# A change to a kernel

A Trainium2 kernel in Tile. Each change is traced through the code before it is run; then its result is given, and at the end why.

## The inputs

From the reference program:

~~~python
D_MODEL = 1024
BATCH = 1
SEQ = 1024
DEPTH = 2
DEC_BATCH = 8
DEC_SEQ = 1
PAST_LEN = 4096
PAGE_SIZE = 128
D_POOL = D_MODEL // 4
POOL_WINDOWS = (2, 4, 8, 16)
N_POOL_GROUPS = 4
POOL_GC = D_POOL // N_POOL_GROUPS
POOL_BUF = 15
D_SGU = D_MODEL // 4
CHUNK = 128
N_SGU_GROUPS = 4
SGU_GC = D_SGU // N_SGU_GROUPS
HEAD_DIM = 64
N_HEADS = (D_MODEL // 2) // HEAD_DIM
N_KV_HEADS = 2
Q_PER_KV = N_HEADS // N_KV_HEADS
D_ATTN = N_HEADS * HEAD_DIM
D_KV = N_KV_HEADS * HEAD_DIM
WINDOW = 128
BLOCK = 128
ROPE_THETA = 10000.0
N_BRANCHES = 3
SPLIT_SIZES = (D_POOL, D_POOL, D_SGU, D_SGU, D_SGU, D_ATTN, D_KV, D_KV, D_ATTN, N_BRANCHES * D_MODEL)
D_IN = 2 * D_POOL + 3 * D_SGU + 2 * D_ATTN + 2 * D_KV + N_BRANCHES * D_MODEL
V_OFF = 2 * D_POOL + 3 * D_SGU + D_ATTN + D_KV
ALPHA = (2.0 * DEPTH) ** 0.25
BETA = (8.0 * DEPTH) ** -0.25
LN_EPS = 1e-5
NEG_INF = -1e30
kernel_name = "hybrid_pool_sgu_swa_decoder_step"
_drawn_inputs = setup_inputs
def setup_inputs(seed: int = 0) -> dict:
    key = jax.random.key(seed)
    ks = jax.random.split(key, 20)
    f32 = jnp.float32
    nrm = lambda k, s: jax.random.normal(k, s, dtype=f32)
    w_in = nrm(ks[5], (DEPTH, D_MODEL, D_IN)) * D_MODEL ** -0.5
    w_in = w_in.at[:, :, V_OFF:V_OFF + D_KV].multiply(BETA)
    return {
        "x_prompt": nrm(ks[0], (BATCH, SEQ, D_MODEL)),
        "x_sample": nrm(ks[1], (DEC_BATCH, DEC_SEQ, D_MODEL)),
        "state_pool": nrm(ks[2], (DEPTH, DEC_BATCH, POOL_BUF, D_POOL)),
        "cache_k_win": nrm(ks[3], (DEPTH, DEC_BATCH, WINDOW, N_KV_HEADS, HEAD_DIM)),
        "cache_v_win": nrm(ks[4], (DEPTH, DEC_BATCH, WINDOW, N_KV_HEADS, HEAD_DIM)),
        "w_in": w_in,
        "b_gate": 0.02 * nrm(ks[6], (DEPTH, N_BRANCHES, D_MODEL)),
        "pool_w": nrm(ks[7], (DEPTH, N_POOL_GROUPS, POOL_GC, POOL_GC)) * POOL_GC ** -0.5,
        "pool_scale": 1.0 + 0.1 * nrm(ks[8], (DEPTH, D_POOL)),
        "sgu_ln_g": 1.0 + 0.1 * nrm(ks[9], (DEPTH, D_SGU)),
        "sgu_ln_b": 0.02 * nrm(ks[10], (DEPTH, D_SGU)),
        "sgu_w": nrm(ks[11], (DEPTH, N_SGU_GROUPS, CHUNK, CHUNK)) * CHUNK ** -0.5,
        "sgu_b": 1.0 + 0.1 * nrm(ks[12], (DEPTH, N_SGU_GROUPS, CHUNK)),
        "attn_sinks": 0.5 * nrm(ks[13], (DEPTH, N_HEADS)),
        "w_proj_a": nrm(ks[14], (DEPTH, D_POOL, D_MODEL)) * D_POOL ** -0.5 * BETA,
        "w_proj_b": nrm(ks[15], (DEPTH, D_SGU, D_MODEL)) * D_SGU ** -0.5 * BETA,
        "w_proj_c": nrm(ks[16], (DEPTH, D_ATTN, D_MODEL)) * D_ATTN ** -0.5 * BETA,
        "w_out": nrm(ks[17], (DEPTH, D_MODEL, D_MODEL)) * D_MODEL ** -0.5 * BETA,
        "ln_g": 1.0 + 0.1 * nrm(ks[18], (DEPTH, D_MODEL)),
        "ln_b": 0.02 * nrm(ks[19], (DEPTH, D_MODEL)),
    }
def setup_inputs(seed=0):
    import zlib
    import numpy as np
    out = dict(_drawn_inputs(seed))
    spreads = {}
    factors = {'b_gate': 8.0,
     'pool_scale': 8.0,
     'sgu_ln_b': 2.739,
     'sgu_b': 7.159,
     'attn_sinks': 33.448,
     'w_proj_c': 4.652}
    for name, (base, spread) in spreads.items():
        noise = np.random.default_rng([zlib.crc32(name.encode()), seed]).standard_normal(out[name].shape)
        drawn = base * np.exp(spread * noise) if base else spread * noise
        out[name] = __import__('jax').numpy.asarray(drawn.astype(out[name].dtype))
    for name, factor in factors.items():
        out[name] = (out[name] * factor).astype(out[name].dtype)
    return out
~~~

## The kernel

This version passes the check below. Parts that the changes do not touch are left out, as marked.

~~~python
from collections import deque
from contextlib import ExitStack
import concourse.bass as bass
import concourse.tile as tile
from concourse import mybir
from concourse._compat import with_exitstack
F32 = mybir.dt.float32
F32R = mybir.dt.float32r
AF = mybir.ActivationFunctionType
ALU = mybir.AluOpType
AX = mybir.AxisListType
PSUM = bass.MemoryType.PSUM
DRAM = bass.MemoryType.DRAM
L = 2
HT = 516
S = 1024
NB = 8
NS = 8
T = S + NS
DM = 1024
SEGS = ((0, 384), (384, 384), (768, 264))
ALPHA = 4.0 ** 0.25
EPS = 1e-5
class Jobs:
    def __init__(self):
        self.tick = 0
        self.lists = [deque(), deque(), deque(), deque()]
        self.pace = 1.45
        self.at = {}
        self.free = 0
    def add(self, which, run, key=None, after=()):
        self.lists[which].append((run, key, after))
    def mark(self, key):
        self.at[key] = self.tick
    def _run(self, q):
        run, key, _ = q.popleft()
        pe = run()
        if key is not None:
            self.mark(key)
        return pe is not False
    def _ready(self, q):
        return q and all(k in self.at and self.tick >= self.at[k] + lag for k, lag in q[0][2])
    def pump(self):
        self.tick += 1
        self._pump()
        if self._ready(self.lists[3]):
            self._run(self.lists[3])
    def _pump(self):
        for i in (0, 2, 1):
            q = self.lists[i]
            while self._ready(q):
                if i == 1 and self.tick < self.free:
                    break
                if self._run(q):
                    if i == 1:
                        self.free = max(self.free, self.tick - 1) + self.pace
                    return
    def need(self, key):
        if key in self.at:
            return
        q = next(q for q in self.lists if any(j[1] == key for j in q))
        while key not in self.at:
            for k, _ in q[0][2]:
                self.need(k)
            self._run(q)
class Feed:
    def __init__(self, nc, new, items):
        self.nc, self.new, self.items, self.raw = nc, new, deque(items), deque()
    def stage(self, n=1):
        for _ in range(n):
            if self.items:
                src = self.items.popleft()
                c = src.free_size()
                t = self.new()[:, 0:c]
                self.nc.sync.dma_start(out=t, in_=src)
                self.raw.append(t)
def split(nc, h, lo, raw, eng=None):
    nc.scalar.activation(h, raw, AF.Copy)
    (eng or nc.vector).tensor_tensor(lo, raw, h.bitcast(F32), op=ALU.subtract)
@with_exitstack
def trunk_kernel(
    ctx: ExitStack,
    tc: tile.TileContext,
    xb, xs, xp, xst, wA, wB, wS, wP, wO, lcol, lrow, kcT, ck, cv, hist, ln, tab, c_a, c_b,
    y_o, ys_o, spp_o, kp_o, vp_o, sps_o, ks_o, vs_o, cv_o,
):
    nc = tc.nc
    V, A, G, PE, SP = nc.vector, nc.scalar, nc.gpsimd, nc.tensor, nc.sync
    const = ctx.enter_context(tc.tile_pool(name="const", bufs=1))
    lay = ctx.enter_context(tc.tile_pool(name="lay", bufs=1))
    big = ctx.enter_context(tc.tile_pool(name="big", bufs=1))
    wrp = ctx.enter_context(tc.tile_pool(name="wrp", bufs=6))
    stp = ctx.enter_context(tc.tile_pool(name="stp", bufs=3))
    wlp = ctx.enter_context(tc.tile_pool(name="wlp", bufs=4))
    whp = ctx.enter_context(tc.tile_pool(name="whp", bufs=4))
    w2 = ctx.enter_context(tc.tile_pool(name="w2", bufs=4))
    app = ctx.enter_context(tc.tile_pool(name="app", bufs=4))
    sm = ctx.enter_context(tc.tile_pool(name="sm", bufs=4))
    acc = ctx.enter_context(tc.tile_pool(name="acc", bufs=4, space=PSUM))
    att = ctx.enter_context(tc.tile_pool(name="att", bufs=4, space=PSUM))
    drm = ctx.enter_context(tc.tile_pool(name="drm", bufs=1, space=DRAM))
    ctx.enter_context(tc.manual_schedule())
    def t_acc():
        return acc.tile([128, 512], F32, tag="acc", name="acc")
    def t_two():
        return t_acc(), t_acc()
    def t_att():
        return att.tile([128, 512], F32, tag="att", name="att")
    def t_w2():
        return w2.tile([128, HT], F32, tag="w2", name="w2")
    def t_ap():
        return app.tile([128, HT], F32, tag="ap", name="ap")
    def t_st(dt=F32):
        return stp.tile([128, HT], dt, tag="st", name="st")
    def t_sm(n, name, bufs=4):
        return sm.tile([128, n], F32, tag=name, name=name, bufs=bufs)
    def t_u(s, shape, dt=F32, name="u"):
        return big.tile([128] + shape, dt, tag=s, name=f"{name}{s}")
    def t_p(dt=F32R, name="p"):
        return big.tile([128, 4, T], dt, tag="p", name=name)
    XH = big.tile([128, 8, T], F32R, name="XH")
    XL = big.tile([128, 8, T], F32R, name="XL")
    XS = big.tile([128, 8, 40], F32R, name="XS")
    x2d = [drm.tile([128, DM], F32, name=f"x2d{b}") for b in range(NB)]
    x2d.append(drm.tile([NS, DM], F32, name="x2ds"))
    vnd = drm.tile([128, NB, 256], F32, name="vnd")
    vnsd = drm.tile([NS, 256], F32, name="vnsd")
    gd = [[drm.tile([128, T], F32, name=f"gd{i}{d}") for d in range(8)] for i in range(3)]
    def row_bcast(src, n, parts=128):
        return bass.AP(tensor=src.tensor, offset=src.offset, ap=[[0, parts], [1, n]])
    def blk(b):
        return slice(b * 128, b * 128 + 128) if b < NB else slice(S, T)
    def rows(b):
        return 128 if b < NB else NS
    def order():
        for l in range(L):
# ... lines 137 to 146 left out
    feed = Feed(nc, lambda: wrp.tile([128, 512], F32, tag="wr", name="wr"), order())
    todo, ready, cur = deque(), deque(), {}
    def entry(raw, stage=0):
        n = raw.free_size()
        h = whp.tile([128, 512], F32R, tag="wh", name="wh")
        lo = wlp.tile([128, 512], F32R, tag="wl", name="wl")
        split(nc, h[:, 0:n], lo[:, 0:n], raw)
        ready.append((h, lo))
        feed.stage(stage)
    def prep(n=1):
        for _ in range(n):
            if todo:
                todo.popleft()()
    def plan(l):
        for _ in range(10):
            todo.append(lambda: entry(feed.raw.popleft(), 1))
        sums = {}
        def first(p):
            a11, a21, a22, a12 = [feed.raw[i] for i in range(4)]
            s1, s2 = t_st(), t_st()
            G.tensor_tensor(s1[:, 0:512], a21, a22, op=ALU.add)
            G.tensor_tensor(s2[:, 0:512], s1[:, 0:512], a11, op=ALU.subtract)
            sums[p] = [s1[:, 0:512], s2[:, 0:512]]
        def second(p):
            raws = [feed.raw.popleft() for _ in range(4)]
            a11, a21, a22, a12 = raws
            s4 = t_st()
            G.tensor_tensor(s4[:, 0:512], a12, sums[p][1], op=ALU.subtract)
            G.tensor_tensor(a21, a11, a21, op=ALU.subtract)
            sums[p] += [a21, s4[:, 0:512], a22, a12]
            entry(a11, 1)
        def a22(p):
            entry(sums[p][4], 2)
            if p < 17:
                first(p + 1)
        for p in range(18):
            if p == 0:
                todo.append(lambda: (first(0), second(0)))
            else:
                todo.append(lambda p=p: second(p))
            todo.append(lambda p=p: entry(sums[p][1]))
            todo.append(lambda p=p: entry(sums[p][5]))
            todo.append(lambda p=p: entry(sums[p][2], 1))
            todo.append(lambda p=p: entry(sums[p][0]))
            todo.append(lambda p=p: a22(p))
            todo.append(lambda p=p: entry(sums.pop(p)[3]))
        for d in range(8):
            for _ in range(2):
                todo.append(lambda: entry(feed.raw.popleft(), 1))
            if d >= 4:
                todo.append(lambda: cur["w0"].prep())
    class Slices:
        def __init__(self, slots, cols=512):
            self.h, self.lo, self.slots, self.cols = {}, {}, slots, cols
        def prep(self, n=1):
            for _ in range(n):
                k, c = len(self.h), self.cols
                if k < 8:
                    if len(self.slots) == 4 and k == 0:
                        self.p = t_p(name="slp")
                    t = self.p[:, k] if len(self.slots) == 4 and k < 4 else t_u(self.slots[k % len(self.slots)], [T], F32R, "sl")
                    self.h[k], self.lo[k] = t[:, 0:c], t[:, 512:512 + c]
                    split(nc, self.h[k], self.lo[k], feed.raw.popleft())
                    feed.stage()
    ident = const.tile([128, 128], F32, name="ident")
    cb = const.tile([128, 428], F32, name="cb")
    mask = cb[:, 0:384]
    rc = cb[:, 384:416].rearrange("p (j t) -> p j t", j=2)
    iw = cb[:, 416:420]
    dm = cb[0:64, 420:428]
    mhalf = const.tile([128, 1], F32, name="mhalf")
    LC = {}
    def load_layer(l):
        c = LC[l]
        t = lay.tile([128, 1055], F32, name="lcol")
        SP.dma_start(out=t, in_=lcol[l])
        c["v"], c["skr"] = t[:, 0:30], t[0:64, 1054:1055]
        c["bs"] = t[:, 30:286].rearrange("p (j t) -> p j t", j=2)
        c["bd"] = t[:, 286:542].rearrange("p (j t) -> p j t", j=2)
        c["wT"] = t[:, 542:1054].rearrange("p (g t) -> p g t", g=4)
    def load_rows(l):
        c = LC[l] = {}
        r = lay.tile([128, 520], F32, name="lrow")
        SP.dma_start(out=r, in_=row_bcast(lrow[l], 520))
        c["sg"], c["sb"], c["sk"] = r[:, 0:256], r[:, 256:512], r[:, 512:520]
    def prep_layer(l):
        c = LC[l]
        c["skn"] = lay.tile([128, 8], F32, name="skn")
        V.tensor_scalar(c["skn"], c["sk"], -1.0, None, op0=ALU.mult)
        c["skrn"] = lay.tile([64, 1], F32, name="skrn")
        V.tensor_scalar(c["skrn"], c["skr"], -1.0, None, op0=ALU.mult)
        c["h"] = lay.tile([128, 26], F32, name="halves")
        V.tensor_scalar(c["h"], c["v"][:, 0:26], 0.5, None, op0=ALU.mult)
        for g in range(4):
            G.affine_select(c["wT"][:, g, :], c["wT"][:, g, :], pattern=[[1, 128]], base=0,
                            channel_multiplier=-1, compare_op=ALU.is_ge, fill=0.0)
    def load_ln(l):
        c = LC[l]
        t = [t_ap()[:, 0:512] for _ in range(4)]
        c["lng"], c["lnb"] = t[0:2], t[2:4]
        for i, t in enumerate(c["lng"] + c["lnb"]):
            SP.dma_start(out=t, in_=row_bcast(ln[l, i * 512:i * 512 + 512], 512))
    def rstd_of(mv, n, eps):
        V.tensor_scalar(mv[:n, 1:2], mv[:n, 1:2], eps, None, op0=ALU.add)
        G.tensor_tensor(mv[:n, 1:2], mv[:n, 1:2], mhalf[:n], op=ALU.pow)
    def mm_rows(b, w, jobs, late=False):
        p, n = t_acc(), w.cols
        if b < NB:
            terms = [[(XH, w.h[k], k), (XH, w.lo[k], k), (XL, w.h[k], k)] for k in range(8)]
            if late:
                terms = [t[0:2] for t in terms] + [t[2:3] for t in terms]
            for i, t in enumerate(terms):
                for j, (x, c, k) in enumerate(t):
                    PE.matmul(p[:, 0:n], x[:, k, blk(b)], c, start=(i == 0 and j == 0),
                              stop=(i == len(terms) - 1 and j == len(t) - 1))
                if i % 2:
                    jobs.pump()
            return p
        for k in range(8):
            for j, c in enumerate((w.h[k], w.lo[k])):
                PE.matmul(p[0:40, 0:n], XS[:, k, :], c, start=(k == 0 and j == 0), stop=(k == 7 and j == 1))
            if k % 2:
                jobs.pump()
        t = t_w2()
        A.activation(t[0:NS, 0:n], p[32:32 + NS, 0:n], AF.Copy)
        V.tensor_tensor(t[0:NS, 0:n], t[0:NS, 0:n], p[0:NS, 0:n], op=ALU.add)
        return t[:, 0:n]
    def stack_sample():
        A.activation(XS[:, :, 0:NS], XH[:, :, S:T].bitcast(F32), AF.Copy)
        V.tensor_copy(XS[:, :, 32:32 + NS], XL[:, :, S:T].bitcast(F32))
    class Layer:
        def __init__(self, l):
            self.l, self.c, self.jobs = l, LC[l], Jobs()
            self.s, self.pt, self.res, self.rr, self.row, self.y = [{} for _ in range(6)]
            self.late, self.step, self.out = deque(), 0, []
            self.jobs.pace = 2.8
            self.kT = t_u("u10", [T], F32, "kT")
            self.v = t_u("u11", [NB, 128], F32, "v")
            self.vs = lay.tile([NS, 128], F32, name="vs")
        def a0(self, b, w, late=False):
            self.a0_post(b, mm_rows(b, w, self.jobs, late))
        def a0_post(self, b, p):
            l, n, c = self.l, rows(b), self.c
            v_dst = self.v[:, b, :] if b < NB else self.vs
            vn_dst = t_w2()[:, 0:256]
            A.activation(v_dst[:n], p[:n, 0:128], AF.Copy)
            sv = t_sm(8, "sv", 3)
            st, mv = sv[:, 0:6], sv[:, 6:8]
            V.bn_stats(st[:n], p[:n, 128:384])
            V.bn_aggr(mv[:n], st[:n])
            rstd_of(mv, n, EPS)
            vn = vn_dst[:n]
            V.scalar_tensor_tensor(vn, p[:n, 128:384], mv[:n, 0:1], c["sg"][:n], op0=ALU.subtract, op1=ALU.mult)
            V.scalar_tensor_tensor(vn, vn, mv[:n, 1:2], c["sb"][:n], op0=ALU.mult, op1=ALU.add)
            self.send()
            if b < NB:
                self.out.append((vnd[:, b], vn_dst))
            if b == NB - 1:
                self.out.append((vp_o[l], v_dst))
            elif b == NB:
                self.out += [(vs_o[l, :, 127, :], self.vs), (cv_o[l], vn), (vnsd, vn)]
        def send(self):
            for dst, src in self.out:
                SP.dma_start(out=dst, in_=src)
            self.out = []
        def load_tab(self):
            self.tab = [t_u(f"u{6 + i}", [T], F32, "tab") for i in range(2)]
            for i in range(2):
                SP.dma_start(out=self.tab[i], in_=tab[i])
        def rope(self, j):
            w = ready.popleft(), ready.popleft()
            cos, sin = self.tab
            for s in range(3):
                p, e, n = self.unit(w, s)
                if s < 2 and len(ready) < 2:
                    prep()
                if s == 1:
                    self.send()
                dst, t = (self.kT if j == 0 else self.ycr[:, j - 1, :])[:, e], t_w2()
                for a in range(0, 128, 32):
                    b = a ^ 32
                    A.activation(t[a:a + 32, 0:n], p[b:b + 32], AF.Copy)
                V.tensor_tensor(dst, p, cos[:, e], op=ALU.mult)
                V.tensor_tensor(t[:, 0:n], t[:, 0:n], sin[:, e], op=ALU.mult)
                V.tensor_tensor(dst, dst, t[:, 0:n], op=ALU.add)
            if j == 0:
                G.tensor_copy(self.ke[:, :, 128], self.kT[:, S:T])
                self.jobs.mark("k")
                self.jobs.add(0, self.keys_out, None, [("k", 16)])
        def keys_out(self):
            l, ps, t = self.l, t_att(), t_w2()
            PE.transpose(ps[:, 0:128], self.kT[:, S - 128:S], ident)
            PE.transpose(ps[:NS, 128:256], self.kT[:, S:T], ident)
            A.activation(t[:, 0:128], ps[:, 0:128], AF.Copy)
            A.activation(t[:NS, 128:256], ps[:NS, 128:256], AF.Copy)
            A.dma_start(out=kp_o[l], in_=t[:, 0:128])
            A.dma_start(out=ks_o[l, :, 127, :], in_=t[:NS, 128:256])
        def open_p(self):
            self.ycr = t_p(F32, "yc")
        def load_sample(self):
            l = self.l
            self.ke = t_u("u4", [NS, 129], F32, "ke")
            self.vc = t_u("u5", [NS, 128], F32, "vc")
            SP.dma_start(out=self.ke[:, :, 0:128], in_=kcT[l])
            SP.dma_start(out=self.vc, in_=cv[l].rearrange("b s d -> s b d"))
            for s_out, s_in in ((ks_o, ck), (vs_o, cv)):
                SP.dma_start(out=s_out[l, :, 0:127, :], in_=s_in[l, :, 1:128, :])
        def open_m(self):
            smp = t_u("u8", [960], F32, "smp")
            self.qz, self.ss = smp[:, 0:576], smp[:, 576:960]
            G.memset(self.qz, 0.0)
        def fill_q(self):
            qd = self.qz.rearrange("p (a b) -> p a b", b=72)
            for kv in range(2):
                h = kv * 64
                A.activation(qd[h:h + 64, :, kv * 4:kv * 4 + 4], self.ycr[h:h + 64, :, S:T].rearrange("p g b -> p b g"),
                             AF.Copy, scale=-0.125)
            return False
        def att_keys(self, n):
            if n == 0:
                ks = [t_u(f"u{4 + kv}", [1024], F32R, "ks") for kv in range(2)]
                self.ks = [t[:, 0:768].rearrange("p (a s t) -> p a s t", a=2, s=3) for t in ks]
                self.qs = [t[:, 768:1024].rearrange("p (g t) -> p g t", g=2) for t in ks]
            for kv in range(2):
                h, o, ks = kv * 64, 64 - kv * 64, self.ks[kv][:, :, n % 3]
                src = self.kT[h:h + 64, blk(n)]
                for r in (h, o):
                    G.tensor_copy(ks[r:r + 64, 0], src)
                for r in (h, o):
                    G.tensor_tensor(ks[r:r + 64, 1], src, ks[h:h + 64, 0].bitcast(F32), op=ALU.subtract)
            return False
        def att_query(self, q):
            n, p, kv = q
            h, o, qs = kv * 64, 64 - kv * 64, self.qs[kv]
            src = self.ycr[h:h + 64, 2 * p:2 * p + 2, blk(n)]
            A.activation(qs[h:h + 64], src, AF.Copy, scale=-0.125)
            V.scalar_tensor_tensor(qs[o:o + 64], src, -0.125, qs[h:h + 64].bitcast(F32), op0=ALU.mult, op1=ALU.subtract)
            return False
        def att_sides(self, n):
            if n == 0:
                return (0,)
            return (n - 1, n) if n % 3 else (n, n - 1)
        def two(self, t):
            return t[:, 0:2], t[:, 2:4]
# ... lines 391 to 413 left out
        def att_norm(self, q):
            st, nm, su = self.s[q]
            w = 256 if q[0] else 128
            V.tensor_tensor(su, su, nm, op=ALU.add)
            V.reciprocal(su, su)
            for i in range(2):
                o = st[:, i * 256:i * 256 + w]
                V.tensor_scalar(o, o, su[:, i:i + 1], None, op0=ALU.mult)
            return False
        def att_tr(self, q):
            st = self.s.pop(q)[0]
            ps = t_att()
            w = 512 if q[0] else 256
            for side in range(2 if q[0] else 1):
                for i in range(2):
                    o = (side * 2 + i) * 128
                    PE.transpose(ps[:, o:o + 128], st[:, i * 256 + side * 128:i * 256 + side * 128 + 128], ident)
            t = self.pt[q] = t_ap()
            A.activation(t[:, 0:w], ps[:, 0:w], AF.Copy)
# ... lines 433 to 446 left out
        def queue_att(self):
            J = self.jobs
            qs = [(n, p, kv) for n in range(NB) for p in range(2) for kv in range(2)]
            def keys(n):
                J.add(1, lambda: self.att_keys(n), ("K", n), [("k", 5)])
            def query(q):
                if 0 < q[0] < NB - 1 and q[1:] == (0, 1):
                    keys(q[0] + 1)
                J.add(1, lambda: self.att_query(q), ("Q", q), [("rope", 3)])
            def sc(q):
                J.add(1, lambda: self.att_scores(q), ("S", q), [(("Q", q), 1), (("K", 1), 4)])
            def norm(q):
                J.add(1, lambda: self.att_norm(q), ("N", q), [(("S", q), 2)])
            def tr(q):
                n, p, kv = q
                J.add(1, lambda: self.att_tr(q), ("T", q), [(("N", q), 4 if q == qs[0] else 1)])
            def pv(q):
                n, p, kv = q
                if kv:
                    J.add(1, lambda: self.att_pv(n, p), ("P", n, p), [(("T", q), 1)])
# ... lines 467 to 499 left out
        def sample_tr(self):
            ps = t_att()
            PE.transpose(ps[:, 0:64], self.ss[:64, 0:128], ident[:64, :64])
            PE.transpose(ps[:NS, 64:128], self.ss[:64, 136:144], ident[:64, :64])
            V.tensor_copy(self.ss[:, 256:320], ps[:, 0:64])
            V.tensor_copy(self.ss[:NS, 320:384], ps[:NS, 64:128])
        def sample_pv(self):
            ps = t_att()
            PE.matmul(ps[:, 0:64], self.vs, self.ss[:NS, 320:384], start=True, stop=False)
            for b in range(NS):
                PE.matmul(ps[:, b * 8:b * 8 + 8], self.vc[:, b, :], self.ss[:, 256 + b * 8:264 + b * 8],
                          start=False, stop=(b == 7))
            pv = ps[:, 0:64].rearrange("p (b k g) -> p k g b", b=NS, k=2)
            for kv in range(2):
                h = kv * 64
                V.tensor_copy(self.ycr[h:h + 64, :, S:T], pv[h:h + 64, kv])
        def queue_sample(self):
            J = self.jobs
            J.add(0, self.fill_q, "qz", [("rope", 5)])
            J.add(0, self.sample_scores, "ss", [("qz", 3)])
            J.add(0, self.sample_tr, "st", [("ss", 4)])
            J.add(0, self.sample_pv, "sp", [("st", 4)])
        def unit(self, w, s):
            o, n = SEGS[s]
            p = t_acc()
            for k in range(8):
                (h, lo), c = w[k // 4], slice(k % 4 * 128, k % 4 * 128 + 128)
                for j, (a, b) in enumerate(((h, XH), (h, XL), (lo, XH))):
                    PE.matmul(p[:, 0:n], a[:, c], b[:, k, o:o + n], start=(k == 0 and j == 0), stop=(k == 7 and j == 2))
                if k % 2:
                    self.jobs.pump()
            return p[:, 0:n], slice(o, o + n), n
        def silu2(self, p, n, dst):
            t = t_w2()
            A.activation(t[:, 0:n], p, AF.Tanh, scale=0.5)
            V.scalar_tensor_tensor(dst, t[:, 0:n], 1.0, p, op0=ALU.add, op1=ALU.mult)
        def out_of(self, O, c, q, s):
            o = q * HT + s * 258
            return O[c][:, o:o + 258]
        def pair_xa(self):
            self.xa = O = [t_u(f"u{6 + j}", [T], F32, "xa") for j in range(2)]
            def use(c, q, s, p):
                if (c, q) == (0, 0):
                    A.activation(self.out_of(O, c, q, s), p, AF.Copy)
            self.pair(use, O)
            t = t_ap()
            SP.dma_start(out=t[:, 0:256], in_=hist[self.l])
            self.st = t[:, 0:256].rearrange("p (j b s) -> p j b s", j=2, b=NS)
            for j in range(2):
                self.pool_sums(j)
        def pair_z(self, us):
            O = [t_u(u, [T], F32, "zy") for u in us]
            self.pair(lambda c, q, s, p: self.silu2(p, 258, self.out_of(O, c, q, s)), O)
            return O
        def queue_mix(self):
            J = self.jobs
            for i in range(2):
                for s in range(3):
                    J.add(2, lambda i=i, s=s: self.pool_mix(i, s), ("mix", i, s), [(("mix", i, s - 1), 1) if s else (("pool", i), 3)])
        def load_vn(self):
# ... lines 560 to 565 left out
            J = self.jobs
# ... lines 567 to 571 left out
        def pair_u(self):
            O = [t_u(f"u{4 + j}", [T], F32, "uu") for j in range(2)]
            def use(c, q, s, p):
                d = self.out_of(self.yb, c, q, s)
                V.scalar_tensor_tensor(d, p, 0.5, d, op0=ALU.mult, op1=ALU.mult)
            self.pair(use, O)
        def fold(self, eng, r, k1, k0):
            (a, ao), (b, bo) = k1, k0
            eng.tensor_tensor(r, XH[:, a, ao:ao + HT].bitcast(F32), XH[:, b, bo:bo + HT].bitcast(F32), op=ALU.subtract)
            eng.tensor_tensor(r, r, XL[:, a, ao:ao + HT].bitcast(F32), op=ALU.add)
            eng.tensor_tensor(r, r, XL[:, b, bo:bo + HT].bitcast(F32), op=ALU.subtract)
# ... lines 583 to 585 left out
            def place(n, k):
                if k % 2 == 0:
                    o = {2: (4, 6), 3: (8, 9), 4: (0, 2)}[n]
                    o = [(x + k // 2 * (2 if n == 3 else 1)) for x in o]
                    self.T[n, k] = [t_u(f"x{x}", [2, HT], F32R, f"T{n}") for x in o]
                return [t[:, k % 2] for t in self.T[n, k - k % 2]]
# ... lines 592 to 607 left out
            def parts(n, k):
                split(nc, *place(n, k), raw[n, k] if n == 2 else raw.pop((n, k)))
                return False
            prev, gap, lag = [("x", 1)], 1 + self.l, 4
            def S_(n, k, lag, *at):
                nonlocal prev
                J.add(3, lambda: sums(n, k), ("T", n, k), prev + list(at))
                prev = [(("T", n, k), lag)]
            def P_(n, k):
                nonlocal prev
                J.add(3, lambda: parts(n, k), ("TT", n, k), prev)
                prev = [(("TT", n, k), gap)]
# ... lines 620 to 638 left out
        def t1_parts(self):
            for k in range(4):
                def part(k=k):
                    split(nc, XH[:, k, HT:T], XL[:, k, HT:T], self.t1.pop((1, k)))
                    return False
                self.jobs.add(3, part, ("T1", k))
        def pool_sums(self, j):
# ... lines 646 to 648 left out
            X, Y = [t_u(f"u{4 + 6 * j + i}", [T], F32, "pxy") for i in range(2)]
            tiles, n, J = [X, Y], 0, self.jobs
            def first():
                G.tensor_tensor(X[:, 1:S], x[:, 1:S], x[:, 0:S - 1], op=ALU.add)
                G.tensor_copy(X[:, 0:1], x[:, 0:1])
                return False
            def double(a, b, sh):
                G.tensor_tensor(b[:, sh:S], a[:, sh:S], a[:, 0:S - sh], op=ALU.add)
                G.tensor_copy(b[:, 0:sh], a[:, 0:sh])
                return False
# ... lines 659 to 672 left out
        def pool_widen(self, j, cur, nxt, sh, a, b):
            V.scalar_tensor_tensor(nxt[:, a:b], cur[:, a - sh:b - sh], iw[:, 2 + j:3 + j], cur[:, a:b], op0=ALU.mult, op1=ALU.add)
            if a == sh:
                V.tensor_copy(nxt[:, 0:sh], cur[:, 0:sh])
            return False
        def pool_mean(self, j, pl, a, b):
            x = self.xa[j]
            if a == 16:
                V.tensor_tensor(pl[:, 0:16], pl[:, 0:16], rc[:, j, :], op=ALU.mult)
                V.tensor_tensor(x[:, 0:16], pl[:, 0:16], x[:, 0:16], op=ALU.subtract)
            V.scalar_tensor_tensor(x[:, a:b], pl[:, a:b], iw[:, j:j + 1], x[:, a:b], op0=ALU.mult, op1=ALU.subtract)
            return False
        def pool_sample(self, j):
            l, x = self.l, self.xa[j]
            ss = t_sm(NS, "pss", 1)
            for h in range(2):
                w = 2 ** (2 * j + h + 1)
                V.tensor_reduce(ss[h * 64:h * 64 + 64], self.st[h * 64:h * 64 + 64, j, :, 16 - w:16], axis=AX.X, op=ALU.add)
            V.scalar_tensor_tensor(x[:, S:T], ss, iw[:, j:j + 1], x[:, S:T], op0=ALU.mult, op1=ALU.subtract)
            A.dma_start(out=sps_o[l, :, j], in_=self.st[:, j, :, 1:16])
            return False
        def pool_mix(self, j, s):
            o, n = SEGS[s]
            ps = t_att()
            PE.matmul(ps[:, 0:n], self.c["bd"][:, j, :], self.xa[j][:, o:o + n], start=True, stop=True)
            d = self.ya[j][:, o:o + n]
            V.scalar_tensor_tensor(d, ps[:, 0:n], self.c["h"][:, 24 + j:25 + j], d, op0=ALU.mult, op1=ALU.mult)
        def sgu(self, c, half):
            ps = t_att()
            for i in range(4):
                b = half * 4 + i
                for gg in range(2):
                    g = 2 * c + gg
                    PE.matmul(ps[gg * 64:gg * 64 + 64, i * 128:i * 128 + 128], self.vn[b][:, g * 64:g * 64 + 64],
                              self.c["wT"][:, g, :], start=True, stop=True)
            t = t_w2()[:, 0:512]
            bb = self.c["bs"][:, c, :].rearrange("p (o t) -> p o t", o=1).to_broadcast([128, 4, 128])
            V.tensor_tensor(t.rearrange("p (o t) -> p o t", o=4), ps.rearrange("p (o t) -> p o t", o=4), bb, op=ALU.add)
            d = self.yb[c][:, half * 512:half * 512 + 512]
            V.tensor_tensor(d, d, t, op=ALU.mult)
        def sgu_sample(self, c):
            ps = t_att()
            PE.transpose(ps[:, 0:NS], self.vns[:, c * 128:c * 128 + 128], ident[:NS, :NS])
            t = t_sm(NS, "sgs", 1)
            vv = self.c["v"]
            V.tensor_scalar(t, ps[:, 0:NS], vv[:, 26 + c:27 + c], vv[:, 28 + c:29 + c], op0=ALU.mult, op1=ALU.add)
            d = self.yb[c][:, S:T]
            V.tensor_tensor(d, d, t, op=ALU.mult)
        def quarter(self, n, k):
            if n in (2, 3, 4):
                return [t[:, k % 2] for t in self.T[n, k - k % 2]]
            r, o = {11: (0, 0), 21: (4, 0), 22: (4, HT), 1: (0, HT)}[n]
            return XH[:, r + k, o:o + HT], XL[:, r + k, o:o + HT]
        def product(self, n, ps, first):
            h, lo = ready.popleft()
            for k in range(4):
                c = slice(k * 128, k * 128 + 128)
                xh, xl = self.quarter(n, k)
                for j, (a, b) in enumerate(((h, xh), (h, xl), (lo, xh))):
                    for s in range(2):
                        PE.matmul(ps[s][:, 0:258], a[:, c], b[:, s * 258:s * 258 + 258],
                                  start=(first and k == 0 and j == 0), stop=(k == 3 and j == 2),
                                  skip_group_check=not first)
                    if k * 3 + j in (3, 7):
                        self.jobs.pump()
                    elif k * 3 + j in (1, 5) and len(ready) < 3:
                        prep()
        def pair(self, use, O, extra={}):
            def part(c, q, s):
                o = q * HT + s * 258
                return O[c][:, o:o + 258]
            def add(c, q, a, b):
                for s in range(2):
                    V.tensor_tensor(part(c, q, s), part(*a, s), b[s][:, 0:258], op=ALU.add)
            def out(c, q, p=None):
                for s in range(2):
                    use(c, q, s, p[s][:, 0:258] if p else part(c, q, s))
            pump = self.jobs.pump
            A_, B_ = t_two(), t_two()
            self.product(11, A_, True)
# ... lines 753 to 770 left out
            C_ = t_two()
# ... lines 772 to 787 left out
        def gates(self, i, d, extra={}):
            O = [t_u(s, [T], F32, "g") for s in (("u8", "u9") if d % 4 else ("u6", "u7"))]
            def use(c, q, s, p):
                o = O[c][:, q * HT + s * 258:q * HT + s * 258 + 258]
                A.activation(o, p, AF.Tanh, bias=self.c["h"][:, i * 8 + d + c:i * 8 + d + c + 1], scale=0.5)
                if s and (c, q) in ((1, 0), (0, 1)):
                    A.dma_start(out=gd[i][d + c], in_=O[c])
            self.pair(use, O, extra)
        def gate_c(self, j, extra={}):
            O = [t_u(s, [T], F32, "z") for s in (("u6", "u7") if j else ("u4", "u5"))]
            def use(c, q, s, p):
                e = slice(q * HT + s * 258, q * HT + s * 258 + 258)
                t, o, y = t_w2()[:, 0:258], O[c][:, e], self.ycr[:, j + c, e]
                A.activation(t, p, AF.Tanh, scale=0.5)
                V.scalar_tensor_tensor(o, t, 1.0, p, op0=ALU.add, op1=ALU.mult)
                V.scalar_tensor_tensor(y, o, 0.5, y, op0=ALU.mult, op1=ALU.mult)
            self.pair(use, O, extra)
        def split_y(self, j, eng=None):
            h, lo = [t_u(f"x{4 + 2 * j + i}", [T], F32R, "yh") for i in range(2)]
            split(nc, h, lo, (self.ya + self.yb)[j], eng)
            self.y[j] = (h, lo)
        def split_c(self, g, eng=None):
            h, lo = t_u(f"x{g}", [T], F32R, "ych"), t_u(("u8", "u9", "u10", "u11")[g], [T], F32R, "ycl")
            split(nc, h, lo, self.ycr[:, g, :], eng)
            self.y[4 + g] = (h, lo)
        def open_gates(self):
            steps = [(0, 0), (1, 0), (0, 1), (1, 1), (2, 0), (2, 1)]
            self.steps = steps + [(i, d) for d in range(2, 8) for i in range(3)]
            rest = [x for x in self.steps if x[0]]
            self.slot = {x: 1 + n % 2 for n, x in enumerate(rest)}
            self.next = dict(zip(rest, rest[2:]))
            self.g = {}
        def gate(self, i, d):
            n = self.slot[i, d] if i else d % 2 * 3
            if n not in self.g:
                self.g[n] = t_u(("u4", "u5", "u6", "u7")[n], [T], F32, "gl")
            return self.g[n]
        def load_gate(self, i, d, q):
            if d < 8:
                e = slice(q * HT, q * HT + HT)
                SP.dma_start(out=self.gate(i, d)[:, e], in_=gd[i][d][:, e])
        def merged(self, d, q, m):
            e = slice(q * HT, q * HT + HT)
            split(nc, XH[:, d, e], XL[:, d, e], m)
            self.load_gate(0, d + 2, q)
        def project(self):
            for x, (i, d) in enumerate(self.steps):
                last = d == 7
                if i == 0 or i == 2:
                    w = ready.popleft()
                m, t = self.gate(0, d), self.gate(i, d)
                ks = ((0, 1), (2, 3), (4, 5, 6, 7))[i]
                for q in range(2):
                    ps = t_two() if q else (t_att(), t_att())
                    for k in ks:
                        (h, lo), c = w, slice(k % 4 * 128, k % 4 * 128 + 128)
                        yh, yl = self.y[k]
                        for j, (a, b) in enumerate(((h, yh), (h, yl), (lo, yh))):
                            for s in range(2):
                                o = q * HT + s * 258
                                PE.matmul(ps[s][:, 0:258], a[:, c], b[:, o:o + 258],
                                          start=(k == ks[0] and j == 0), stop=(k == ks[-1] and j == 2))
                    e = slice(q * HT, q * HT + HT)
                    for s in range(2):
                        g = t[:, q * HT + s * 258:q * HT + s * 258 + 258]
                        V.scalar_tensor_tensor(g, g, 1.0, ps[s][:, 0:258], op0=ALU.add, op1=ALU.mult)
                    if i:
                        (V if last else G).tensor_tensor(m[:, e], m[:, e], t[:, e], op=ALU.add)
                        if (i, d) in self.next:
                            self.load_gate(*self.next[i, d], q)
                    if self.late and self.late[0][0] <= self.step:
                        self.late.popleft()[1]()
                    self.step += 1
                    if i == 2:
                        self.late.append((self.step + 1, lambda d=d, q=q, m=m[:, e]: self.merged(d, q, m)))
                    if (i < 2 and q) or (i == 2 and not q and d >= 3):
                        prep()
                if x < 3:
                    self.split_c((1, 3, 2)[x])
                if x == 0:
                    for q in range(2):
                        self.load_gate(0, 1, q)
                if i == 1 and last:
                    prep(len(todo))
                    cur["w0"].prep(4)
            while self.late:
                self.late.popleft()[1]()
            stack_sample()
        def d_load(self, b, h):
            n = rows(b)
            x = self.res[b, h] = t_w2()
            if self.l:
                src = x2d[b]
            else:
                src = xp[blk(b)] if b < NB else xst
            SP.dma_start(out=x[:n, 0:512], in_=src[:, h * 512:h * 512 + 512])
        def d_mm(self, b, h, w):
            n = rows(b)
            x = self.res.pop((b, h))
            p = mm_rows(b, w, self.jobs)
            if h == 0:
                if b < NB:
                    t = t_u(("u11", "u10", "u4", "u5", "x0", "x1", "x2", "x3")[b], [T], F32, "rr")
                    self.row[b] = [t[:, 0:512], t[:, 512:1024]]
                else:
                    self.row[b] = [whp.tile([128, 512], F32, tag="wh", name="rs") for _ in range(2)]
                self.rr[b] = t_sm(16, "rr", 9)
            r = self.row[b][h]
            V.scalar_tensor_tensor(r[:n], x[:n, 0:512], 2 * ALPHA, p[:n], op0=ALU.mult, op1=ALU.add)
            V.bn_stats(self.rr[b][:n, h * 6:h * 6 + 6], r[:n])
        def d_ln(self, b):
            n, c = rows(b), self.c
            rw = self.row[b]
            st, mv = self.rr[b][:, 0:12], self.rr[b][:, 12:14]
            V.bn_aggr(mv[:n], st[:n])
            rstd_of(mv, n, 4 * EPS)
            g, be = c["lng"], c["lnb"]
            if self.l == L - 1 and b == NB - 1:
                for h in range(2):
                    r = rw[h]
                    V.scalar_tensor_tensor(r, r, mv[:, 0:1], g[h], op0=ALU.subtract, op1=ALU.mult)
                for h in range(2):
                    r = rw[h]
                    V.scalar_tensor_tensor(r, r, mv[:, 1:2], be[h], op0=ALU.mult, op1=ALU.add)
                return
            for h in range(2):
                r = rw[h][:n]
                V.tensor_scalar(r, r, mv[:n, 0:1], mv[:n, 1:2], op0=ALU.subtract, op1=ALU.mult)
            for h in range(2):
                r = rw[h][:n]
                V.tensor_tensor(r, r, g[h][:n], op=ALU.mult)
                G.tensor_tensor(r, r, be[h][:n], op=ALU.add)
        def d_out(self, b):
            n = rows(b)
            dst = (y_o[blk(b)] if b < NB else ys_o) if self.l else x2d[b]
            for h in range(2):
                A.dma_start(out=dst[:, h * 512:h * 512 + 512], in_=self.row[b][h][:n])
        def d_tr(self, b):
            rw = self.row[b]
            if b < NB:
                pss = []
                for h in range(2):
                    ps = t_att()
                    pss.append(ps)
                    for i in range(4):
                        PE.transpose(ps[:, i * 128:i * 128 + 128], rw[h][:, i * 128:i * 128 + 128], ident)
                for h in range(2):
                    e = (slice(0, 128), slice(4 * h, 4 * h + 4), blk(b))
                    split(nc, XH[e], XL[e], pss[h].rearrange("p (k t) -> p k t", k=4))
            else:
                ps = t_att()
                for k in range(8):
                    c = (k % 4) * 128
                    PE.transpose(ps[:, k * NS:k * NS + NS], rw[k // 4][:NS, c:c + 128], ident[:NS, :NS])
                split(nc, XH[:, :, S:T], XL[:, :, S:T], ps[:, 0:8 * NS].rearrange("p (k t) -> p k t", k=8))
                stack_sample()
    xraw = {}
    def load_x(b, ks=slice(0, 8)):
        if b not in xraw:
            t = t_u(f"x{b if b < 4 else b + 4}" if b < NB else "u8", [T], F32, "x")
            xraw[b] = t[:, 0:8 * rows(b)].rearrange("p (k t) -> p k t", k=8)
        (A if b in (3, 5, 7) else SP).dma_start(out=xraw[b][:, ks], in_=xb[b][:, ks] if b < NB else xs[:, ks])
    def split_x(b, ks=slice(0, 8)):
        split(nc, XH[:, ks, blk(b)], XL[:, ks, blk(b)], xraw[b][:, ks])
        if b == NB:
            stack_sample()
    WA = ("x4", "x5", "x6", "x7")
    WO = ("x8", "x9", "x10", "x11", "u6", "u7", "u8", "u9")
    lo_k, hi_k = slice(0, 4), slice(4, 8)
    plan(0)
    load_x(0, lo_k)
    feed.stage(2)
    load_x(0, hi_k)
    feed.stage(4)
    load_x(1, lo_k)
    load_x(1, hi_k)
    w0 = Slices(WA, 384)
    split_x(0, lo_k)
    w0.prep(2)
    SP.dma_start(out=ident, in_=c_a)
    for b in range(2, NB + 1):
        load_x(b)
        if b == 2:
            load_rows(0)
    load_layer(0)
    SP.dma_start(out=cb, in_=c_b)
    V.memset(mhalf, -0.5)
    V.memset(XS.bitcast(F32), 0.0)
    split_x(0, hi_k)
    w0.prep(6)
    order_d = [0, 1, 2, 8, 3, 4, 5, 6, 7]
    left = []
    for l in range(L):
        y = Layer(l)
        J = y.jobs
        y.queue_folds()
        for b in range(NB + 1):
            if l == 0 and b == 0:
                split_x(1, lo_k)
                split_x(1, hi_k)
            elif l == 0 and b < NB:
                for a in {1: (2,), 2: (3, 4), 3: (5, 6), 4: (7,), 5: (8,)}.get(b, ()):
                    split_x(a)
            y.a0(b, w0, l == 0 and b == 1)
            if l == 0 and b == 7:
                prep_layer(0)
            if left:
                left.pop(0)()
                if not left:
                    J.mark("x")
            if l == 0 and b == 5:
                J.mark("x")
            if b in (3, 4, 6, 7):
                prep()
            if b == 6:
                y.load_tab()
        J.mark("wA")
        y.load_sample()
        y.open_p()
        for j in range(5):
            y.rope(j)
            if j == 3:
                y.open_m()
            if j == 0:
                y.queue_att()
        J.mark("rope")
        for n in (3, 2, 4):
            for k in range(4):
                J.need(("TT", n, k))
        y.t1_parts()
        y.queue_sample()
        for i in range(3):
            for d in range(0, 8, 2):
                if (i, d) == (0, 2):
                    J.need("sp")
                y.gates(i, d, {3: lambda: J.need(("T1", 3))} if (i, d) == (0, 0) else {})
        J.need(("P", NB - 1, 1))
        y.pair_xa()
        y.ya = y.pair_z(("u8", "u9"))
# ... lines 1027 to 1040 left out
        for q in range(2):
            y.load_gate(1, 1, q)
        cur["w0"] = w0 = Slices(WA)
        y.project()
        load_ln(l)
# ... lines 1046 to 1050 left out
        seq = [(b, h) for h in range(2) for b in order_d]
        for i, (b, h) in enumerate(seq):
            y.d_mm(b, h, w1 if h else w0)
            if i + 2 < len(seq):
                y.d_load(*seq[i + 2])
            if h == 0:
                w1.prep()
            if i == 8 and l + 1 < L:
                w0 = Slices(WA, 384)
                load_rows(l + 1)
                load_layer(l + 1)
            if h:
# ... lines 1063 to 1068 left out
                if l + 1 < L:
                    w0.prep()
                    if j == 6:
                        prep_layer(l + 1)
        if l + 1 < L:
            def fin(b, y=y):
                y.d_tr(b)
                y.d_out(b)
# ... lines 1077 to 1080 left out
_INS = ("xb", "xs", "xp", "xst", "wA", "wB", "wS", "wP", "wO", "lcol", "lrow", "kcT", "ck", "cv", "hist", "ln",
        "tab", "c_a", "c_b")
_OUTS = ((S, DM), (NS, DM), (L, 128, 2, 15), (L, 128, 128), (L, 128, 128), (L, 128, 2, NS, 15),
         (L, NS, 128, 128), (L, NS, 128, 128), (L, NS, 256))
def _constants(np):
    f = np.float32
    inv = np.power(f(10000.0), -np.arange(32, dtype=f) / f(32)).astype(f)
    pos = np.concatenate([np.arange(S), np.full(NS, 4096)]).astype(f)
    ang = (pos[:, None] * inv).astype(f).T
    sin = np.sin(ang)
    tab = np.stack([np.tile(np.cos(ang), (4, 1)), np.tile(np.concatenate([-sin, sin]), (2, 1))])
    win = np.array([2, 4, 8, 16])
    wp = np.stack([np.repeat(win[0:2], 64), np.repeat(win[2:4], 64)], 1)
    cnt = np.minimum(np.arange(16)[None, None, :] + 1, wp[:, :, None])
    up = np.repeat([0.0, 1.0], 64)
    i, j = np.arange(128)[:, None], np.arange(128)[None, :]
    own, before = np.where(j <= i, 0.0, 1e30), np.where(j >= i, 0.0, 1e30)
    dm = np.zeros((128, NS))
    dm[:64] = np.repeat(np.eye(NS), 8, 0)
    c_b = np.concatenate([own, before, own, (1.0 / cnt).reshape(128, 32), 1.0 / wp, up[:, None], up[:, None], dm], 1)
    return {"tab": tab.astype(f), "c_a": np.eye(128, dtype=f), "c_b": c_b.astype(f)}
def kernel(**inputs):
    import numpy as np
# ... lines 1104 to 1108 left out
    xst = x["x_sample"].reshape(NS, DM)
    d["xb"] = xp.reshape(NB, 128, 8, 128).transpose(0, 3, 2, 1)
    d["xs"] = xst.reshape(NS, 8, 128).transpose(2, 1, 0)
    d["xp"], d["xst"] = xp, xst
    w = x["w_in"]
# ... lines 1114 to 1126 left out
    def halves(v):
        return v.reshape(L, 2, 128).transpose(0, 2, 1)
    f = np.float32
    bd = np.zeros((L, 128, 2, 128), f)
    for g in range(4):
        h = slice((g % 2) * 64, (g % 2) * 64 + 64)
        bd[:, h, g // 2, h] = x["pool_w"][:, g]
    skr = np.zeros((L, 128, 1), f)
    skr[:, :64, 0] = np.tile(x["attn_sinks"], (1, NS))
# ... lines 1136 to 1144 left out
    d["kcT"] = d["ck"].transpose(0, 3, 1, 2)
    st = np.zeros((L, 128, 2, NS, 16), f)
    st[..., :15] = x["state_pool"].reshape(L, NS, 15, 2, 128).transpose(0, 4, 3, 1, 2)
    d["hist"] = st.reshape(L, 128, 256)
    d["ln"] = np.concatenate([x["ln_g"], x["ln_b"]], 1)
    nc = _bacc.Bacc("TRN2", target_bir_lowering=False, num_devices=1, dynamic_dma_scratch_size=128)
    arrays, args = {}, []
    for n in _INS:
        a = np.ascontiguousarray(d[n])
        arrays[f"in_{n}_dram"] = a
        args.append(nc.dram_tensor(f"in_{n}_dram", a.shape, mybir.dt.from_np(a.dtype), kind="ExternalInput").ap())
    for i, shape in enumerate(_OUTS):
        args.append(nc.dram_tensor(f"out_{i}_dram", shape, F32, kind="ExternalOutput").ap())
# ... lines 1158 to 1161 left out
    y, ys, spp, kp, vp, sps, ks, vs, cvn = o
# ... lines 1163 to 1174 left out
~~~

## The check

Each version is built for the chip and then run in the instruction-level simulator with its race detector on. The run must end, and the outputs must be finite and agree with the reference within bounds. A version can fail by a data race, a semaphore race, a deadlock, NaN or inf, wrong values, a read of memory that it has not written, or a refusal by the build. The simulator fills memory that was never written with NaN and refuses most reads of bytes that still belong to an earlier tile. Tile gives a tile its slot at its first write; tiles of one tag take their slots in the order in which the code first writes them, while other ready work may be reordered; a deadlock over slots is found when the kernel is built.

## Change 1, to the kernel above

~~~diff
--- before.py
+++ after.py
@@ -66,12 +66,12 @@
 class Feed:
     def __init__(self, nc, new, items):
         self.nc, self.new, self.items, self.raw = nc, new, deque(items), deque()
-    def stage(self, n=1):
+    def stage(self, n=1, new=None):
         for _ in range(n):
             if self.items:
                 src = self.items.popleft()
                 c = src.free_size()
-                t = self.new()[:, 0:c]
+                t = (new or self.new)()[:, 0:c]
                 self.nc.sync.dma_start(out=t, in_=src)
                 self.raw.append(t)
 def split(nc, h, lo, raw, eng=None):
@@ -198,7 +198,7 @@
     class Slices:
         def __init__(self, slots, cols=512):
             self.h, self.lo, self.slots, self.cols = {}, {}, slots, cols
-        def prep(self, n=1):
+        def prep(self, n=1, stage=1):
             for _ in range(n):
                 k, c = len(self.h), self.cols
                 if k < 8:
@@ -207,7 +207,7 @@
                     t = self.p[:, k] if len(self.slots) == 4 and k < 4 else t_u(self.slots[k % len(self.slots)], [T], F32R, "sl")
                     self.h[k], self.lo[k] = t[:, 0:c], t[:, 512:512 + c]
                     split(nc, self.h[k], self.lo[k], feed.raw.popleft())
-                    feed.stage()
+                    feed.stage(stage)
     ident = const.tile([128, 128], F32, name="ident")
     cb = const.tile([128, 428], F32, name="cb")
     mask = cb[:, 0:384]
@@ -884,25 +884,39 @@
         def d_mm(self, b, h, w):
             n = rows(b)
             x = self.res.pop((b, h))
-            p = mm_rows(b, w, self.jobs)
+            last = self.l == L - 1 and b == NB - 1 and h
+            p = None if last else mm_rows(b, w, self.jobs)
             if h == 0:
                 if b < NB:
                     t = t_u(("u11", "u10", "u4", "u5", "x0", "x1", "x2", "x3")[b], [T], F32, "rr")
                     self.row[b] = [t[:, 0:512], t[:, 512:1024]]
                 else:
                     self.row[b] = [whp.tile([128, 512], F32, tag="wh", name="rs") for _ in range(2)]
-                self.rr[b] = t_sm(16, "rr", 9)
+                self.rr[b] = t_sm(26, "rr", 9)
             r = self.row[b][h]
+            if last:
+                for e in (slice(0, 256), slice(256, 512)):
+                    p, q = t_acc(), e.start // 256
+                    for k in range(8):
+                        for j, (a, c) in enumerate(((XH, w.h[k]), (XH, w.lo[k]), (XL, w.h[k]))):
+                            PE.matmul(p[:, 0:256], a[:, k, blk(b)], c[:, e], start=(k == 0 and j == 0), stop=(k == 7 and j == 2))
+                    V.scalar_tensor_tensor(r[:, e], x[:, e], 2 * ALPHA, p[:, 0:256], op0=ALU.mult, op1=ALU.add)
+                    V.bn_stats(self.rr[b][:, 12 + q * 6:18 + q * 6], r[:, e])
+                return
             V.scalar_tensor_tensor(r[:n], x[:n, 0:512], 2 * ALPHA, p[:n], op0=ALU.mult, op1=ALU.add)
+            if self.l == L - 1 and b == NB - 1:
+                for q in range(2):
+                    V.bn_stats(self.rr[b][:, q * 6:q * 6 + 6], r[:, q * 256:q * 256 + 256])
+                return
             V.bn_stats(self.rr[b][:n, h * 6:h * 6 + 6], r[:n])
         def d_ln(self, b):
             n, c = rows(b), self.c
             rw = self.row[b]
-            st, mv = self.rr[b][:, 0:12], self.rr[b][:, 12:14]
+            st, mv = self.rr[b][:, 0:24 if self.l == L - 1 and b == NB - 1 else 12], self.rr[b][:, 24:26]
             V.bn_aggr(mv[:n], st[:n])
             rstd_of(mv, n, 4 * EPS)
             g, be = c["lng"], c["lnb"]
-            if self.l == L - 1 and b == NB - 1:
+            if self.l == L - 1 and NB - 2 <= b < NB:
                 for h in range(2):
                     r = rw[h]
                     V.scalar_tensor_tensor(r, r, mv[:, 0:1], g[h], op0=ALU.subtract, op1=ALU.mult)
@@ -946,7 +960,7 @@
         if b not in xraw:
             t = t_u(f"x{b if b < 4 else b + 4}" if b < NB else "u8", [T], F32, "x")
             xraw[b] = t[:, 0:8 * rows(b)].rearrange("p (k t) -> p k t", k=8)
-        (A if b in (3, 5, 7) else SP).dma_start(out=xraw[b][:, ks], in_=xb[b][:, ks] if b < NB else xs[:, ks])
+        SP.dma_start(out=xraw[b][:, ks], in_=xb[b][:, ks] if b < NB else xs[:, ks])
     def split_x(b, ks=slice(0, 8)):
         split(nc, XH[:, ks, blk(b)], XL[:, ks, blk(b)], xraw[b][:, ks])
         if b == NB:
@@ -959,22 +973,24 @@
     feed.stage(2)
     load_x(0, hi_k)
     feed.stage(4)
+    feed.stage(2, t_st)
     load_x(1, lo_k)
     load_x(1, hi_k)
     w0 = Slices(WA, 384)
     split_x(0, lo_k)
-    w0.prep(2)
-    SP.dma_start(out=ident, in_=c_a)
+    w0.prep(4)
     for b in range(2, NB + 1):
         load_x(b)
         if b == 2:
             load_rows(0)
     load_layer(0)
+    SP.dma_start(out=ident, in_=c_a)
     SP.dma_start(out=cb, in_=c_b)
+    split_x(0, hi_k)
+    w0.prep(2)
+    w0.prep(2, 0)
     V.memset(mhalf, -0.5)
     V.memset(XS.bitcast(F32), 0.0)
-    split_x(0, hi_k)
-    w0.prep(6)
     order_d = [0, 1, 2, 8, 3, 4, 5, 6, 7]
     left = []
     for l in range(L):
~~~

### Trace

1. The hunks, in order.
   - `Feed.stage` gains `new=None`, so the staged raw tile can come from another allocator.
   - `Slices.prep` gains `stage=1`, the number of weight DMAs issued per slice.
   - `d_mm`: for l = 1, b = 7, h = 1 the 512 columns become two 256-column groups in two `acc` tiles. For l = 1, b = 7, h = 0 the statistics are taken in two halves. Tag `rr` grows from 16 to 26 floats.
   - `d_ln`: `mv` moves to columns 24:26, `st` is 0:24 for the last block, and block 6 of layer 1 joins the fused form.
   - `load_x`: blocks 3, 5 and 7 move from the ACT queue to SP.
   - Prologue: two raws go into `st` tiles, `w0.prep` is split 4 + 2 + 2 (was 2 + 6), and `ident` loading, `mhalf` and the `XS` memset come later.

2. Do the raws still match their slices? Staged before any prep: `feed.stage(2)` and `feed.stage(4)` put items 0-5 in `wr` (6 slots), and `feed.stage(2, t_st)` puts items 6 and 7 in `st` slots 0 and 1. `feed.raw` is a FIFO. `w0.prep(4)` pops items 0-3 and stages 8-11, each into the `wr` slot just split. `w0.prep(2)` pops 4 and 5 and stages 12 and 13. `w0.prep(2, 0)` pops 6 and 7 and stages none. Staged: 6 + 2 + 6 = 14. Consumed: 8. Six remain, all in `wr`. The old code also ended with 14 staged, 8 consumed and 6 left. Counts and item order agree.

3. Can an `st` tile be too narrow, or stay held? It is [128, 516] F32, and `[:, 0:c]` with c at most 512 fits. The body of `order` is left out, but `plan` and `entry` use 512-wide tiles for the same stream. The last readers are the splits for k = 6 and 7, written before the layer loop. The next printed `t_st` calls come in `first(0)`, which follows ten entries in `todo`, so the slots are released by instructions already issued. Three slots serve two early holders. Closed.

4. Could the SP queue block itself? Its order is x0 lo, raws 0-1, x0 hi, raws 2-5, raws 6-7, x1, then raws 8-11. Raw 8 waits for the split of raw 0, which needs only raw 0 and the x0 lo split ahead of it on ACT and Vector. Both loads precede it on SP. Raws 9-11 wait for the splits of raws 1-3, also loaded ahead. Then come x2, rows, x3 to x8, the layer, `ident` and `cb`. Raws 12 and 13 wait for splits k = 4 and 5, which stand behind `split_x(0, hi_k)`, and x0 hi was loaded long before. No SP entry waits on a later SP entry, so there is no cycle.

5. What of the x loads now on SP? x3 goes to tag `x3`, x5 to `x9`, x7 to `x11`, x8 to `u8`. The slices use `p` for k = 0-3 and `x4`-`x7` for k = 4-7. These are disjoint, and an SP DMA into SBUF is as legal as an ACT one. The data dependency to `split_x` is tracked by tile whatever the queue.

6. Are the moved initialisers early enough? `ident` is first read in printed code by `keys_out`, queued after rope. `mhalf` is read by `rstd_of` in the first `a0_post`, inside the layer loop. `XS` is zeroed before the loop, while `stack_sample` first runs in `split_x(8)` at b = 5. Columns 8:32 of `XS` are therefore zero when the sample matmul reads 40 columns. `cb` keeps its place before the loop. Every write precedes its first read.

7. The last half block. `w1` holds 512-column slices: `self.h[k]` is 0:512 and `self.lo[k]` is 512:1024, so `c[:, e]` with 0:256 or 256:512 is in bounds. For each e there are 24 matmuls into one 256-column area. `start` is set only at k = 0, j = 0 and `stop` at k = 7, j = 2. Does the second `start` clear the first group's bits? The Trainium skill's PSUM page says that `first_mm` clears the whole bank's bits, but `t_acc()` is called anew, and two live tiles sit in different banks. The terms are XH·h, XH·lo, XL·h, as in `mm_rows`. `p = None` is never read on this path, because it returns. All four operands lie over 128 partitions, and Vector takes only one PSUM input.

8. This path does not pump `jobs`. Is work lost? Sixteen full `d_mm` calls and one for h = 0 of block 7 pump four times each before it, and the needed jobs were forced earlier with `need`. The fold queue belongs to the layer start. No printed job is left for this last call, though `queue_folds` and `queue_att` are partly left out.

9. Statistics. For block 7, h = 0 writes 0:6 and 6:12 (q = 0, 1), and h = 1 writes 12:18 and 18:24. `d_ln` aggregates 0:24, four equal chunks of 256, so mean and variance over 1024 columns are right. For other blocks h = 0 writes 0:6 and h = 1 writes 6:12, and `st` is 0:12. Would `bn_aggr` meet unwritten columns 12:24? Only for l = 1, b = 7, where all are written. `mv` 24:26 lies inside 26 and overlaps no statistics. Layer 0, block 7 takes the ordinary form in both functions. The conditions agree.

10. `NB - 2 <= b < NB` selects blocks 6 and 7 and leaves out block 8, whose rows are 8. For block 6, `(r - mean) * g` followed by `* rstd + be` equals the old result up to rounding. `r`, `g[h]` and `be[h]` are [128, 512] and start at partition 0. The elided loop lines near 1063 call these routines; nothing printed gives them another `mv` column.

11. Space. `rr` goes from 64 to 104 bytes, padded to 128, times 9: 576 bytes more. Printed tiles in bytes: const 2272; lay 7008; XH, XL, XS 67328; twenty u/x tags 82560; p 16512; wr 12288; st 6240; wl and wh 16384; w2 and app 16640; printed `sm` tags 1312. The sum is 228544 against 229376 (224 KiB), less a scratch of 128 if that argument counts bytes. At most about 700 bytes stay for the small `sm` tags in the left-out attention lines. Four slots of a 4-float tag take 128 bytes, so several fit. The total cannot be completed, but the printed part does not overflow.

12. Weighing. No printed line gives a wrong index, an unordered access or a cycle. The riskiest new access is the `bn_aggr` over 24 columns, closed by the four `bn_stats` writes under the same l and b condition. The remaining risk is the narrow SBUF margin. The forecast is that the version will pass.

Verdict before the run: it passes the check (chance of passing: 87 in 100).

### Result

The version passed the check. It also gave the right result on a Trainium2 chip.

## Why change 1 passed

A near version deadlocked:

~~~text
DeadlockException: Deadlock detected!
Tile wr_217 (needed by I-218, InstDMACopy from kernel.py::75) is waiting for a slot of tag 'wr' (without tag= or offset=, a tile's tag is its name) of pool 'wrp' (bufs=6); all of that tag's slots are held by wr_167, wr_171, wr_175, wr_202, wr_207, wr_212.
Tile w2_410 (needed by I-417, InstTensorScalarPtr from kernel.py::299) is waiting for a slot of tag 'w2' (without tag= or offset=, a tile's tag is its name) of pool 'w2' (bufs=4); all of that tag's slots are held by w2_253, w2_289, w2_328, w2_367.
If the tiles on a line above must be live at the same time, raise bufs= for their tag or give some of them another tag.
[cut]
~~~

From that version to this one (the hunks that bear on the fault; 2 others are left out):

~~~diff
--- before.py
+++ after.py
@@ -199,5 +199,5 @@
         def __init__(self, slots, cols=512):
             self.h, self.lo, self.slots, self.cols = {}, {}, slots, cols
-        def prep(self, n=1):
+        def prep(self, n=1, stage=1):
             for _ in range(n):
                 k, c = len(self.h), self.cols
@@ -208,5 +208,5 @@
                     self.h[k], self.lo[k] = t[:, 0:c], t[:, 512:512 + c]
                     split(nc, self.h[k], self.lo[k], feed.raw.popleft())
-                    feed.stage()
+                    feed.stage(stage)
     ident = const.tile([128, 128], F32, name="ident")
     cb = const.tile([128, 428], F32, name="cb")
@@ -974,5 +988,6 @@
     SP.dma_start(out=cb, in_=c_b)
     split_x(0, hi_k)
-    w0.prep(4)
+    w0.prep(2)
+    w0.prep(2, 0)
     V.memset(mhalf, -0.5)
     V.memset(XS.bitcast(F32), 0.0)
~~~

The place that could most easily have broken is the count of raw tiles waiting in tag `wr`. `feed.stage(2)`, `feed.stage(4)` and `feed.stage(2, t_st)` put raws 0-5 in the six `wr` slots and raws 6-7 in `st`. Slices 0-5 each free a `wr` slot and stage one raw. Slices 6 and 7 free only `st` slots, so `w0.prep(2, 0)` stages nothing. Six raws, 8-13, then fill six slots.

The near version ended with `w0.prep(4)`, which staged 14 and 15 as well: eight raws for six slots. By the id spacing, the entry after block 3 likely freed the oldest, which let wr_212 in. wr_217, the eighth, still waits, which matches the six holders listed. The next entry stands after `y.a0(4, ...)`, whose `vn` likely is w2_410. The four w2 holders are likely the `vn` tiles of blocks 0-3. Their readers are the `vnd` DMAs of `send`, on SP behind the DMA into wr_217. That closes the cycle.

The rule comes from the message (a tile waits for a slot of its tag) together with the written order on SP. `rr` and the split last half block are not named in the message.

The trace in hindsight. The forecast was right. Step 2 decided it: 6 + 2 + 6 = 14 staged, 8 consumed, six left, "all in `wr`", which recounts correctly against `bufs=6`. The space sum of 228544 bytes also recounts.

The reasons are incomplete. Step 2 compares totals but does not say what a seventh or eighth `wr` raw would do. Step 4 shows no cycle among the prologue loads but does not follow the `vnd` sends behind them on SP. Step 12 names `bn_aggr` as riskiest, while the near run points to `stage`.

Steps 8 and 11 left doubts on omitted lines. The pass settles that the build found room and that the outputs hold.

To carry over. When some prefetched tiles move to another tag but their refills still go to the old one, count the outstanding tiles per tag after each refill. Then check whether a DMA waiting for a slot stands ahead, on its queue, of the stores that the freeing work needs.
